# A change to a kernel

A Trainium2 kernel in raw Bass. Each change is traced through the code before it is run; then its result is given, and at the end why.

## The inputs

From the reference program:

~~~python
D_MODEL = 1024
BATCH = 1
SEQ = 256
DEPTH = 1
ATT_HEADS = 8
HEAD_DIM = 64
ATT_WIDTH = ATT_HEADS * HEAD_DIM
MOBA_BLOCK = 256
MOBA_TOPK = 3
MOBA_QCHUNK = 32
REL_BUCKETS = 32
REL_MAX_DIST = 128
SSM_WIDTH = D_MODEL // 2
SSM_GROUP = 16
SSM_GROUPS = SSM_WIDTH // SSM_GROUP
SSM_STATE = 64
DT_MIN = 1e-3
DT_MAX = 1e-1
N_BRANCH = 2
IN_WIDTH = 3 * ATT_WIDTH + SSM_WIDTH + N_BRANCH * D_MODEL
N_EXPERTS = 32
TOP_K = 4
D_FF = D_MODEL
SWIGLU_ALPHA = 1.702
SWIGLU_LIMIT = 7.0
MOE_BLOCK = 256
RMS_EPS = 1e-6
N_MOD = 6
kernel_name = "hybrid_s5_moba_moe_adaln_block"
_drawn_inputs = setup_inputs
def setup_inputs(seed: int = 0) -> dict:
    key = jax.random.key(seed)
    ks = iter(jax.random.split(key, 32))
    f32 = jnp.float32
    L, D, G, P, C = DEPTH, D_MODEL, SSM_GROUPS, SSM_STATE, SSM_GROUP
    def nrm(shape, scale):
        return jax.random.normal(next(ks), shape, f32) * scale
    return {
        "x": nrm((BATCH, SEQ, D), 1.0),
        "c": nrm((BATCH, D), 1.0),
        "rel_bias": nrm((REL_BUCKETS, ATT_HEADS), 0.5),
        "w_ada": nrm((L, D, N_MOD * D), 0.5 * D ** -0.5),
        "b_ada": nrm((L, N_MOD * D), 0.02),
        "g_pre_mix": 1.0 + nrm((L, D), 0.05),
        "g_post_mix": 1.0 + nrm((L, D), 0.05),
        "g_pre_ffn": 1.0 + nrm((L, D), 0.05),
        "g_post_ffn": 1.0 + nrm((L, D), 0.05),
        "w_in": nrm((L, D, IN_WIDTH), D ** -0.5),
        "ssm_a_re": -0.5 + nrm((L, G, P), 0.01),
        "ssm_a_im": math.pi * jnp.arange(P, dtype=f32)[None, None, :] + nrm((L, G, P), 0.01),
        "ssm_log_dt": jax.random.uniform(next(ks), (L, G), f32,
                                         minval=math.log(DT_MIN), maxval=math.log(DT_MAX)),
        "ssm_b_re": nrm((L, G, P, C), (2 * C) ** -0.5),
        "ssm_b_im": nrm((L, G, P, C), (2 * C) ** -0.5),
        "ssm_c_re": nrm((L, G, C, P), (2 * P) ** -0.5 * 4.0),
        "ssm_c_im": nrm((L, G, C, P), (2 * P) ** -0.5 * 4.0),
        "ssm_d": nrm((L, SSM_WIDTH), 1.0),
        "w_glu": nrm((L, SSM_WIDTH, 2 * SSM_WIDTH), SSM_WIDTH ** -0.5),
        "w_ssm_out": nrm((L, SSM_WIDTH, D), SSM_WIDTH ** -0.5),
        "w_att_out": nrm((L, ATT_WIDTH, D), ATT_WIDTH ** -0.5),
        "w_out": nrm((L, D, D), D ** -0.5),
        "w_router": nrm((L, D, N_EXPERTS), D ** -0.5),
        "b_router": nrm((L, N_EXPERTS), 0.01),
        "w_exp_in": nrm((L, N_EXPERTS, D, 2 * D_FF), D ** -0.5),
        "b_exp_in": nrm((L, N_EXPERTS, 2 * D_FF), 0.01),
        "w_exp_out": nrm((L, N_EXPERTS, D_FF, D), D_FF ** -0.5),
        "b_exp_out": nrm((L, N_EXPERTS, D), 0.01),
    }
def setup_inputs(seed=0):
    import zlib
    import numpy as np
    out = dict(_drawn_inputs(seed))
    spreads = {}
    factors = {'g_post_ffn': 4.236,
     'ssm_a_re': 6.972,
     'b_router': 4.014,
     'b_exp_in': 8.0,
     'b_exp_out': 8.0}
    for name, (base, spread) in spreads.items():
        noise = np.random.default_rng([zlib.crc32(name.encode()), seed]).standard_normal(out[name].shape)
        drawn = base * np.exp(spread * noise) if base else spread * noise
        out[name] = __import__('jax').numpy.asarray(drawn.astype(out[name].dtype))
    for name, factor in factors.items():
        out[name] = (out[name] * factor).astype(out[name].dtype)
    return out
~~~

## The kernel

This version passes the check below. Parts that the changes do not touch are left out, as marked.

~~~python
from contextlib import ExitStack
import math
import numpy as np
# ... lines 4 to 9 stand in the diff
ACT = mybir.ActivationFunctionType
AX = mybir.AxisListType.X
P = 128
D = 1024
T = 256
TT = T // P
KD = D // P
# ... lines 17 to 20 left out
GROUPS, GC, GP = 32, 16, 64
ST = GROUPS * GP // P
BUCKETS, MAX_DIST = 32, 128
NE, TOPK, FF = 32, 4, 1024
CAP = P
LIMIT, ALPHA = 7.0, 1.702
EPS = 1e-6
MASKED = -1.0e30
NOWHERE = 1000.0
GELU_C = math.sqrt(2.0 / math.pi)
ROUND = 12582912.0
C_ID, C_ONE, C_TRI, C_IOTA = 0, P, 2 * P, 3 * P
C_EVEN = 4 * P
C_ODD = C_EVEN + 1
C_HOT = C_ODD + 1
N_HOT = 2 * T - 1
C_N = C_HOT + N_HOT
MIX = (["sh1a", "sh1b", "sc1a", "sc1b", "u", "q", "k", "v", "ga0", "ga1",
        "gt1a", "gt1b", "sh2a", "sh2b", "sc2a", "sc2b", "gs0", "gs1", "glu", "ao", "so",
        "gt2a", "gt2b", "wo0", "wo1"])
ADA = ["sh1a", "sh1b", "sc1a", "sc1b", "gt1a", "gt1b", "sh2a", "sh2b", "sc2a", "sc2b", "gt2a", "gt2b"]
# ... lines 42 to 49 stand in the diff
        FILLS.append((name, 0, "dve"))
    elif name in ("glu", "ao"):
        FILLS += [(name, b, "act") for b in range(4)]
# ... lines 53 to 57 left out
def used_up(n):
    return 1 + max(f for f, (name, _, _) in enumerate(FILLS) if name == MIX[n])
# ... lines 60 to 81 left out
class Steps:
    def __init__(self, eng, sem):
        self.eng, self.sem, self.n, self.at = eng, sem, 0, 0
    def do(self, ins):
        ins.then_inc(self.sem, 1)
        self.n += 1
    def settle(self):
        self.eng.wait_ge(self.sem, self.at + self.n)
def build(nc, x, c, rel_bias, w_ada, b_ada, g_pre_mix, g_post_mix, g_pre_ffn, g_post_ffn, w_in,
          ssm_a_re, ssm_a_im, ssm_log_dt, ssm_b_re, ssm_b_im, ssm_c_re, ssm_c_im, ssm_d, w_glu,
          w_ssm_out, w_att_out, w_out, w_router, b_router, w_exp_in, b_exp_in, w_exp_out, b_exp_out,
          const, bias_line, bias_rows, out):
    ctx = ExitStack()
    with ctx:
        def sb(name, shape, dt=F32):
# ... lines 97 to 103 stand in the diff
        row_a = sb("row_a", [P, D])
# ... lines 105 to 113 stand in the diff
        at = [0]
        def carve(n, where=None):
            start = at[0] if where is None else where
            if where is None:
                at[0] += n
                assert at[0] <= 19712
            return work[:, start:start + n]
        ident = cst[:, C_ID:C_ID + P]
        ones = cst[:, C_ONE:C_ONE + P]
        tri = cst[:, C_TRI:C_TRI + P]
        iota = cst[:, C_IOTA:C_IOTA + P]
# ... lines 125 to 135 left out
        ssm_flat = carve(3584)
# ... lines 137 to 139 left out
        attn_flat = carve(2304)
# ... lines 141 to 144 left out
        BT = btct[:, 0:1024].rearrange("p (r j s) -> p r j s", r=2, j=4)
        CT = btct[:, 1024:2048].rearrange("p (r j s) -> p r j s", r=2, j=4)
        row_g2 = btct[:, 0:1024]
        bada = carve(1024).rearrange("p (b n) -> p b n", b=2)
        grow = carve(512)
        cond_b = carve(1024).rearrange("p (k m) -> p k m", k=KD)
        b_in = qk_flat[:, 0:512].rearrange("p (r s c) -> p r s c", r=2, s=ST)
        b_bar = qk_flat[:, 512:1536].rearrange("p (r s c) -> p r s c", r=2, s=ST)
        b_tmp = qk_flat[:, 1536:1792].rearrange("p (s c) -> p s c", s=ST)
# ... lines 154 to 193 stand in the diff
            sm[0] += n
            assert sm[0] <= 640
            return small[:, sm[0] - n:sm[0]]
        vcol = little(60)
        ldt, cond_c, dcol = vcol[:, 0:16], vcol[:, 16:24], vcol[:, 24:28]
        are, aim = vcol[:, 28:44], vcol[:, 44:60]
        ss = little(2)
        ms = little(2)
# ... lines 202 to 207 stand in the diff
        msk = little(64).rearrange("p (a e) -> p a e", a=TT)
        gat = little(64).rearrange("p (a e) -> p a e", a=TT)
        one_hot = little(32)
        top = little(16).rearrange("p (a e) -> p a e", a=TT)
# ... lines 212 to 218 stand in the diff
        bias_out, bias_in = sem("bias_out"), [sem("bias_in0"), sem("bias_in1")]
        moe_in = sem("moe_in")
        fill_done, dve_emptied, act_emptied = sem("fill_done"), sem("dve_emptied"), sem("act_emptied")
        emptied_sem = {"dve": dve_emptied, "act": act_emptied}
        v_step, a_step, g_step = sem("v_step"), sem("a_step"), sem("g_step")
        relb_ready, vrow_ready = sem("relb_ready"), sem("vrow_ready")
        vrow_turned, vcol_ready, cond_ready = sem("vrow_turned"), sem("vcol_ready"), sem("cond_ready")
        dt_ready, theta_ready, sine_ready, gauss = sem("dt_ready"), sem("theta_ready"), sem("sine_ready"), sem("nhalf_ready")
        bc_padded, bc_turned, bc_ready = sem("bc_padded"), sem("bc_turned"), sem("bc_ready")
        bline_done, bline_ready = sem("bline_done"), sem("bline_ready")
        squares, rstd_ready, normed = sem("squares"), sem("rstd_ready"), sem("normed")
        h_turned, hT_ready, rT_ready = sem("h_turned"), sem("hT_ready"), sem("rT_ready")
        bu_done, bu_read, x_ready, y_done = sem("bu_done"), sem("bu_read"), sem("x_ready"), sem("y_done")
        y_read = sem("y_read")
        s_done, logits_ready, exp_done, probs_ready, p_turned, pT_ready = (
            sem("s_done"), sem("logits_ready"), sem("exp_done"), sem("probs_ready"), sem("p_turned"), sem("pT_ready"))
        pv_done, att_ready, max_ready = sem("pv_done"), sem("att_ready"), sem("max_ready")
        gelu_in, gelu_th, gelu_out = sem("gelu_in"), sem("gelu_th"), sem("gelu_out")
        glu_ready, merged_ready = sem("glu_ready"), sem("merged_ready")
        x1_ready = sem("x1_ready")
# ... lines 239 to 260 stand in the diff
        @block.sync
        def _(sp):
            def source(name):
# ... lines 264 to 274 left out
                col = {"q": 0, "k": 1, "v": 2, "u": 3, "ga0": 4, "ga1": 5, "gs0": 6, "gs1": 7}[name] * 512
                return w_in[0][:, col:col + 512], 8
            sp.dma_start(cst[:, :], const[:, 0:C_HOT]).then_inc(const_in, 16)
            sp.dma_start(hot, const[0:BUCKETS + 1, C_HOT:C_N]).then_inc(const_in, 16)
            for n, name in enumerate(MIX):
                s = n % MIX_SLOTS
                if n >= MIX_SLOTS:
# ... lines 282 to 308 stand in the diff
            sp.wait_ge(stored, 16 * TT)
        @block.gpsimd
        def _(pool):
# ... lines 312 to 384 left out
            pool.wait_ge(h_turned, 4)
            for a in range(TT):
                pool.dma_start(xs[:, a, :], x[0, a * P:(a + 1) * P, :]).then_inc(x_again, 16)
# ... lines 388 to 394 stand in the diff
            for n in range(TT):
                root(n, EPS, 4 + n)
            for n in range(TT):
                root(n, EPS, 6 + n)
        @block.tensor
        def _(pe):
            seen = {s: 0 for s in range(MIX_SLOTS)}
            def arrive(name):
                n = MIX.index(name)
                pe.wait_ge(slot_in[n % MIX_SLOTS], 16 * (n // MIX_SLOTS + 1))
# ... lines 405 to 417 left out
            def ada(name):
# ... lines 419 to 422 left out
                for k in range(KD):
                    mm = pe.matmul(b[:, :], cond_b[:, k, :], w[:, k, :], start=k == 0, stop=k == KD - 1)
                mm.then_inc(fill_done, 1)
            def features(name, b, k_n, rhs):
# ... lines 427 to 430 left out
                for m in range(2):
                    col = (2 * b + m) * P
                    for k in range(k_n):
                        mm = pe.matmul(out_b[:, m * T:(m + 1) * T], w[:, k, col:col + P], rhs[:, k, :],
                                       start=k == 0, stop=k == k_n - 1)
                mm.then_inc(fill_done, 1)
            def tokens(name, a, lhs):
# ... lines 438 to 441 left out
                for k in range(KD):
                    mm = pe.matmul(out_b[:, :], lhs[:, k, a * P:(a + 1) * P], w[:, k, :],
# ... lines 444 to 519 left out
            def scores(h):
# ... lines 521 to 526 left out
                for a in range(TT):
                    mm = pe.matmul(o[:, a * P:a * P + (a + 1) * P], qT[r:r + 64, h // 2, a * P:(a + 1) * P],
# ... lines 529 to 532 left out
            for h in range(HEADS):
# ... lines 534 to 538 left out
                for b in range(3):
                    mm = pe.transpose(bank[6 + h % 2][:, b * P:(b + 1) * P], lg_m[h % 2][:, b * P:(b + 1) * P], ident)
# ... lines 541 to 573 left out
            for g in range(4):
                if g == 0:
                    pe.wait_ge(normed, 2 * TT)
                if g >= 2:
                    pe.wait_ge(rT_ready, g - 1)
                for kk in range(2):
                    for a in range(TT):
                        k = 2 * g + kk
                        mm = pe.transpose(bank[6 + g % 2][:, kk * T + a * P:kk * T + (a + 1) * P],
# ... lines 583 to 589 stand in the diff
                              start=k == 0, stop=False)
                mm = pe.matmul(bank[0][:, a * NE:(a + 1) * NE], ones[0:1, :], br[:, :], start=False, stop=True)
            mm.then_inc(logit_done, 1)
            pe.wait_ge(mask_ready, 1)
            pe.matmul(bank[1][:, 0:NE], tri, msk[:, 0, :], start=True, stop=True)
            pe.matmul(bank[1][:, NE:2 * NE], ones, msk[:, 0, :], start=True, stop=False)
            pe.matmul(bank[1][:, NE:2 * NE], tri, msk[:, 1, :], start=False, stop=True)
            pe.matmul(bank[1][:, 2 * NE:3 * NE], ones, msk[:, 0, :], start=True, stop=False)
            pe.matmul(bank[1][:, 2 * NE:3 * NE], ones, msk[:, 1, :], start=False, stop=True).then_inc(rank_done, 1)
            for a in range(TT):
                mm = pe.transpose(bank[2][0:NE, a * P:(a + 1) * P], gat[:, a, :], ident)
            mm.then_inc(gates_turned, 1)
            pe.wait_ge(gT_ready, 1)
            for a in range(TT):
                for n in range(2):
# ... lines 605 to 657 stand in the diff
                up(i, 1)
                if before:
                    for q in range(4):
                        combine(i - 1, q)
                pe.wait_ge(acc_done, 4 * i + 1)
                up(i, 2)
# ... lines 664 to 691 stand in the diff
            act.wait_ge(vcol_ready, 1)
            act.activation(m4[:, 0:8], cond_c, ACT.Tanh, scale=0.5).then_inc(dt_ready, 1)
# ... lines 694 to 698 left out
            act.activation(ec, theta, ACT.Sin, scale=0.5).then_inc(sine_ready, 1)
            act.wait_ge(bline_done, 1)
            act.wait_ge(vrow_turned, 1)
            act.activation(bline, bank[6][0:HEADS, 0:N_HOT], ACT.Copy).then_inc(bline_ready, 1)
# ... lines 703 to 742 left out
            for h in range(HEADS):
                act.wait_ge(max_ready, h + 1)
                lo = lg_m[h % 2]
# ... lines 746 to 772 left out
            for n in range(TT):
                act.activation(junk, y_sb[:, n, :], ACT.Square, accum_out=ss[:, n:n + 1]).then_inc(squares, 1)
                act.wait_ge(squares, TT + n + 1)
            for n in range(TT):
                act.wait_ge(x1_ready, n + 1)
                act.activation(junk, xs[:, n, :], ACT.Square, accum_out=ss[:, n:n + 1]).then_inc(squares, 1)
                act.wait_ge(squares, 2 * TT + n + 1)
            for g in range(4):
                act.wait_ge(h_turned, 4 + g + 1)
                act.activation(rT[:, 2 * g:2 * g + 2, :].rearrange("p k t -> p (k t)"), bank[6 + g % 2][:, :],
                               ACT.Copy).then_inc(rT_ready, 1)
            act.wait_ge(top_ready, 1)
            for a in range(TT):
                act.activation(topx[:, a, 0:TOPK], top[:, a, 0:TOPK], ACT.Exp, bias=ms2[:, a:a + 1],
# ... lines 787 to 821 stand in the diff
                act.wait_ge(squares, 3 * TT + n + 1)
        @block.vector
        def _(dve):
            V = Steps(dve, v_step)
            tt, ts, stt = dve.tensor_tensor, dve.tensor_scalar, dve.scalar_tensor_tensor
            def chain(ins):
                V.do(ins)
                V.settle()
            dve.wait_ge(vec_in, 80)
            dve.tensor_copy(vrow[0:ST, :].rearrange("s (a p) -> s a p", a=2),
                            ldt_in.rearrange("s (a o) -> s a o", o=1).broadcast_to([ST, 2, GP])).then_inc(vrow_ready, 1)
# ... lines 833 to 837 left out
            for k in range(KD):
                last = ts(cond_b[:, k, :], ones, cond_c[:, k:k + 1], 0.5, ALU.mult, ALU.mult)
# ... lines 840 to 1033 left out
            for a in range(TT):
                chain(dve.max_index(idx[:, a, :], top[:, a, :], lgr[:, a, :]))
                last = ts(ms2[:, a:a + 1], top[:, a, 0:1], -1.0, None, ALU.mult)
            last.then_inc(top_ready, 1)
# ... lines 1038 to 1041 left out
            for a in range(TT):
                chain(ts(topx[:, a, 0:TOPK], topx[:, a, 0:TOPK], m2[:, a:a + 1], None, ALU.mult))
                for j in range(TOPK):
                    key = idf[:, a, j:j + 1]
                    if j == 0:
                        chain(ts(msk[:, a, :], iota[:, 0:NE], key, None, ALU.is_equal))
                        chain(ts(gat[:, a, :], iota[:, 0:NE], key, topx[:, a, 0:1], ALU.is_equal, ALU.mult))
                    else:
                        chain(stt(msk[:, a, :], iota[:, 0:NE], key, msk[:, a, :], ALU.is_equal, ALU.add))
# ... lines 1051 to 1123 stand in the diff
                dve.wait_ge(rstd_ready, 3 * TT + a + 1)
                stt(acc[:, a, :], acc[:, a, :], rstd[:, a:a + 1], row_g2, ALU.mult, ALU.mult).then_inc(acc_init, 1)
                dve.wait_ge(acc_init, 2 + a)
                tt(xs[:, a, :], xs[:, a, :], acc[:, a, :], ALU.add).then_inc(out_ready, 1)
# ... lines 1128 to 1147 left out
~~~

## The check

Each version is built for the chip and then run in the instruction-level simulator with its race detector on. The run must end, and the outputs must be finite and agree with the reference within bounds. A version can fail by a data race, a semaphore race, a deadlock, NaN or inf, wrong values, a read of memory that it has not written, or a refusal by the build. The simulator fills memory that was never written with NaN and refuses most reads of bytes that still belong to an earlier tile.

## Change 1, to the kernel above

~~~diff
--- before.py
+++ after.py
@@ -4,6 +4,7 @@
 import concourse.bass as bass
 from concourse import mybir
 F32 = mybir.dt.float32
+F32R = mybir.dt.float32r
 I32 = mybir.dt.int32
 U32 = mybir.dt.uint32
 ALU = mybir.AluOpType
@@ -42,8 +43,11 @@
 G_USERS = [n for n in ADA if n[:2] != "sh"]
 ADA_COL = {n: 512 * (2 * ["sh1", "sc1", "gt1", "sh2", "sc2", "gt2"].index(n[:3]) + (n[3] == "b")) for n in ADA}
 MIX_SLOTS = 4
-SLOTS = 6
 PW = 4096
+HALVES = 12
+HW = 2048
+RAW = 6
+SPLIT = 3
 FILLS = []
 for name in MIX:
     if name in ADA:
@@ -97,7 +101,6 @@
             return ctx.enter_context(nc.sbuf_tensor(name, shape, dt))
         def sem(name):
             return ctx.enter_context(nc.semaphore(name))
-        ring = sb("ring", [P, SLOTS, PW])
         cst = sb("cst", [P, C_HOT])
         xs = sb("xs", [P, TT, D])
         hT = sb("hT", [P, KD, T])
@@ -105,9 +108,29 @@
         row_b = sb("row_b", [P, D])
         row_g = sb("row_g", [P, D])
         small = sb("small", [P, 640])
-        work = sb("work", [P, 19712])
-        flag = sb("flag", [P, 1], I32)
+        flag = sb("flag", [P, 8], I32)
         idx = sb("idx", [P, TT, 8], U32)
+        with ExitStack() as mixer:
+            ring = mixer.enter_context(nc.sbuf_tensor("ring", [P, MIX_SLOTS + 2, PW], F32))
+            work = mixer.enter_context(nc.sbuf_tensor("work", [P, 19712], F32))
+        w_hi = sb("w_hi", [P, SPLIT, HW], F32R)
+        w_lo = sb("w_lo", [P, SPLIT, HW], F32R)
+        w_raw = sb("w_raw", [P, RAW, HW])
+        h2_hi, h2_lo = sb("h2_hi", [P, TT, D], F32R), sb("h2_lo", [P, TT, D], F32R)
+        b1_hl = sb("b1_hl", [2 * NE, 2 * FF], F32R)
+        xe_hi, xe_lo = sb("xe_hi", [P, KD, P], F32R), sb("xe_lo", [P, KD, P], F32R)
+        aT_hi, aT_lo = sb("aT_hi", [P, KD, P], F32R), sb("aT_lo", [P, KD, P], F32R)
+        y_hi, y_lo = sb("y_hi", [P, D], F32R), sb("y_lo", [P, D], F32R)
+        pick = sb("pick", [P, TT, P], F32R)
+        pick_t = sb("pick_t", [P, TT, P], F32R)
+        pickT = sb("pickT", [P, T], F32R)
+        sel = sb("sel", [2 * NE, P], F32R)
+        ident_r = sb("ident_r", [P, P], F32R)
+        gate_hl = sb("gate_hl", [P, TT, 2 * NE, 2], F32R)
+        route = sb("route", [P, 704])
+        gap = sb("gap", [P, 15104 - 14272])
+        sb("row_g2_place", [P, D])
+        tail = sb("tail", [P, 3072])
         psum = ctx.enter_context(nc.psum_tensor("psum", [P, 8, 512], F32))
         bank = [psum[:, i, :] for i in range(8)]
         bu_re, bu_im = psum[:, 0:2, 0:T], psum[:, 0:2, T:2 * T]
@@ -154,40 +177,36 @@
         b_tmp2 = qk_flat[:, 1792:2048].rearrange("p (s c) -> p s c", s=ST)
         c_in = ssm_flat[:, 0:512].rearrange("p (r j s) -> p r j s", r=2, j=4)
         c_pad = ssm_flat[:, 512:1536].rearrange("p (r j s) -> p r j s", r=2, j=4)
-        tab_c = ring[:, 4, :].rearrange("p (s t) -> p s t", s=ST)
-        tab_s = ring[:, 5, :].rearrange("p (s t) -> p s t", s=ST)
+        tab_c = ring[:, MIX_SLOTS, :].rearrange("p (s t) -> p s t", s=ST)
+        tab_s = ring[:, MIX_SLOTS + 1, :].rearrange("p (s t) -> p s t", s=ST)
         tab_1 = ta_flat.rearrange("p (s t) -> p s t", s=ST)
         tab_2 = ao_flat.rearrange("p (s t) -> p s t", s=ST)
         vrow = attn_flat[0:64, 0:P]
         ldt_in = attn_flat[0:ST, 140:142]
         relb = attn_flat[0:BUCKETS + 1, 128:128 + HEADS]
         bline = attn_flat[0:HEADS, 256:256 + N_HOT]
-        junk = attn_flat[:, 1024:2048]
+        junk = ssm_flat[:, 2304:3328]
         hot = ssm_flat[0:BUCKETS + 1, 1600:1600 + N_HOT]
         gv = ssm_flat[:, 0:1024]
         gt_ = ssm_flat[:, 1024:2048]
         gluT = gv.rearrange("p (j t) -> p j t", j=KS)
         rT = ta_flat.rearrange("p (k t) -> p k t", k=KD)
         y_sb = qk_flat.rearrange("p (a n) -> p a n", a=TT)
-        at[0] = 1024
-        acc = carve(2048).rearrange("p (a n) -> p a n", a=TT)
-        b1all = carve(2048)[0:NE, :]
-        xeT = carve(1024).rearrange("p (k s) -> p k s", k=KD)
-        actT = carve(1024).rearrange("p (k s) -> p k s", k=KD)
-        act_t = carve(1024)
-        y_e = carve(1024)
-        g_c, u_c, th_c = carve(512), carve(512), carve(512)
-        pick = carve(256).rearrange("p (a s) -> p a s", a=TT)
-        pickg = carve(256).rearrange("p (a s) -> p a s", a=TT)
-        pickT = carve(256)
-        sel = carve(128)[0:NE, :]
-        wr = carve(256).rearrange("p (k e) -> p k e", k=KD)
-        row_of = carve(130).rearrange("p (a e) -> p a e", a=TT)
-        gate_of = carve(130).rearrange("p (a e) -> p a e", a=TT)
-        b2all = carve(1024)[0:NE, :]
-        gT = carve(T)[0:NE, :]
-        br = carve(NE)[0:1, :]
-        assert at[0] <= 13824
+        acc = hT[:, :, :].rearrange("p k t -> p (k t)").rearrange("p (a n) -> p a n", a=TT)
+        g_c, u_c, th_c = row_a[:, 0:512], row_a[:, 512:1024], row_b[:, 0:512]
+        act_t = row_g[:, :]
+        ro = [0]
+        def routing(n):
+            ro[0] += n
+            assert ro[0] <= 704
+            return route[:, ro[0] - n:ro[0]]
+        wr = routing(256).rearrange("p (k e) -> p k e", k=KD)
+        row_of = routing(130).rearrange("p (a e) -> p a e", a=TT)
+        gT = routing(T)[0:NE, :]
+        br = routing(NE)[0:1, :]
+        sel_table = row_b[0:2 * NE, 512:512 + NE + 1]
+        b1_raw = tail[0:2 * NE, 0:2 * FF]
+        b2all = tail[0:NE, 2 * FF:2 * FF + D]
         h2 = hT[:, :, :].rearrange("p k t -> p (k t)").rearrange("p (a n) -> p a n", a=TT)
         sm = [0]
         def little(n):
@@ -202,6 +221,8 @@
         rstd = little(2)
         nhalf = little(2)
         lam, theta, rho, ec, es, zre, zim, m1, m2, m3, m4 = (little(16) for _ in range(11))
+        gate_s = little(1)
+        two_gates = little(2)
         mx = little(2)
         sums = little(2)
         lgr = little(64).rearrange("p (a e) -> p a e", a=TT)
@@ -212,7 +233,9 @@
         topx = little(16).rearrange("p (a e) -> p a e", a=TT)
         idf = little(16).rearrange("p (a e) -> p a e", a=TT)
         ms2 = little(2)
-        slot_in = [sem(f"slot_in{s}") for s in range(SLOTS)]
+        slot_in = [sem(f"slot_in{s}") for s in range(MIX_SLOTS)]
+        raw_in = [sem(f"raw_in{s}") for s in range(RAW)]
+        hi_ready, lo_ready, w_used = sem("hi_ready"), sem("lo_ready"), sem("w_used")
         const_in, vec_in, x_in, param_in, x_again = sem("const_in"), sem("vec_in"), sem("x_in"), sem("param_in"), sem("x_again")
         bada_in = [sem("bada_in0"), sem("bada_in1")]
         grow_in = sem("grow_in")
@@ -239,22 +262,25 @@
         logit_done, top_ready, topexp, mask_ready, rank_done, route_ready = (
             sem("logit_done"), sem("top_ready"), sem("topexp"), sem("mask_ready"), sem("rank_done"), sem("route_ready"))
         gates_turned, gT_ready, b2_done, acc_init = sem("gates_turned"), sem("gT_ready"), sem("b2_done"), sem("acc_init")
-        sel_ready, pick_ready, pickg_ready = sem("sel_ready"), sem("pick_ready"), sem("pickg_ready")
+        sel_ready, pick_ready, pick_t_ready = sem("sel_ready"), sem("pick_ready"), sem("pick_t_ready")
+        h2_hi_ready, h2_ready, b1_hi_ready, b1_ready = sem("h2_hi_ready"), sem("h2_ready"), sem("b1_hi_ready"), sem("b1_ready")
         up_done, g_ready, gate_th, act_ready = sem("up_done"), sem("g_ready"), sem("gate_th"), sem("act_ready")
-        gather_done, xe_ready = sem("gather_done"), sem("xe_ready")
-        act_turned, actT_ready = sem("act_turned"), sem("actT_ready")
+        gather_hi, gather_lo, xe_hi_ready, xe_ready = sem("gather_hi"), sem("gather_lo"), sem("xe_hi_ready"), sem("xe_ready")
+        act_turned, aT_hi_ready, aT_ready = sem("act_turned"), sem("aT_hi_ready"), sem("aT_ready")
         pick_turned, pickT_ready = sem("pick_turned"), sem("pickT_ready")
-        down_done, ye_ready = sem("down_done"), sem("ye_ready")
+        y_hi_ready, ye_ready = sem("y_hi_ready"), sem("ye_ready")
         comb_done, acc_done = sem("comb_done"), sem("acc_done")
         out_ready, stored = sem("out_ready"), sem("stored")
         def broadcast(vec, n0, n1):
             return vec[0:1, n0:n1].broadcast_to([P, n1 - n0])
-        def moe_source(e, s):
-            if s < 4:
-                col = 512 * (s // 2) + FF * (s % 2)
-                return w_exp_in[0][bass.ds(e, 1), :, col:col + 512].rearrange("o (k p) n -> (o p) k n", p=P)
-            r = 512 * (s - 4)
-            return w_exp_out[0][bass.ds(e, 1), r:r + 512, :].rearrange("o (k p) n -> (o p) k n", p=P)
+        def moe_source(e, hs):
+            if hs < 8:
+                which, rows = hs // 2, 512 * (hs % 2)
+                col = 512 * (which // 2) + FF * (which % 2)
+                return w_exp_in[0][bass.ds(e, 1), rows:rows + 512, col:col + 512].rearrange(
+                    "o (k p) n -> (o p) k n", p=P)
+            rows = 256 * (hs - 8)
+            return w_exp_out[0][bass.ds(e, 1), rows:rows + 256, :].rearrange("o (k p) n -> (o p) k n", p=P)
         def slot(s, k):
             return ring[:, s, :].rearrange("p (k n) -> p k n", k=k)
         block = ctx.enter_context(nc.Block())
@@ -282,27 +308,31 @@
                     sp.wait_ge(fill_done, used_up(n - MIX_SLOTS))
                 src, k = source(name)
                 sp.dma_start(slot(s, k), src.rearrange("(k p) n -> p k n", p=P)).then_inc(slot_in[s], 16)
-            for s in range(SLOTS):
-                if s < MIX_SLOTS:
-                    last = max(n for n in range(len(MIX)) if n % MIX_SLOTS == s)
-                    sp.wait_ge(fill_done, used_up(last))
-                else:
-                    sp.wait_ge(x_ready, 8)
-                sp.dma_start(slot(s, 8 if s < 4 else 4), moe_source(0, s)).then_inc(slot_in[s], 16)
-            def expert_weights(i, e):
-                for s in range(SLOTS):
-                    if s < 4:
-                        sp.wait_ge(up_done, 4 * i + (s - 3))
-                    else:
-                        sp.wait_ge(down_done, 2 * i + (s - 5))
-                    sp.dma_start(slot(s, 8 if s < 4 else 4), moe_source(e, s)).then_inc(slot_in[s], 16)
-            with sp.Fori(1, NE) as i:
-                expert_weights(i, i)
+            def load(e, hs):
+                sp.dma_start(w_raw[:, hs % RAW, :].rearrange("p (k n) -> p k n", k=4 if hs < 8 else 2),
+                             moe_source(e, hs)).then_inc(raw_in[hs % RAW], 16)
+            def stream(i0, i1, e0):
+                with sp.Fori(i0, i1 - 1) as i:
+                    for hs in range(RAW, HALVES + RAW):
+                        sp.wait_ge(lo_ready, i * HALVES + (hs - RAW + 1))
+                        load(i - e0 if hs < HALVES else i - e0 + 1, hs % HALVES)
+                for hs in range(RAW, HALVES):
+                    sp.wait_ge(lo_ready, (i1 - 1) * HALVES + hs - RAW + 1)
+                    load(i1 - 1 - e0, hs)
+            sp.wait_ge(fill_done, used_up(max(n for n in range(len(MIX)) if n % MIX_SLOTS == 3)))
+            load(0, 0)
+            load(0, 1)
+            sp.wait_ge(x_ready, 8)
+            for hs in range(2, RAW):
+                load(0, hs)
+            stream(0, NE, 0)
             sp.wait_ge(route_ready, 1)
             more = sp.value_load(flag[0:1, 0:1], min_val=0, max_val=1)
             with sp.If(more > 0):
-                with sp.Fori(NE, 2 * NE) as i:
-                    expert_weights(i, i - NE)
+                for hs in range(RAW):
+                    sp.wait_ge(lo_ready, NE * HALVES - RAW + hs + 1)
+                    load(0, hs)
+                stream(NE, 2 * NE, NE)
             for a in range(TT):
                 sp.wait_ge(out_ready, a + 1)
                 sp.dma_start(out[0, a * P:(a + 1) * P, :], xs[:, a, :]).then_inc(stored, 16)
@@ -388,7 +418,8 @@
             for n in range(TT):
                 root(n, 4.0 * EPS, 2 + n)
             pool.wait_ge(x1_ready, TT)
-            pool.dma_start(b1all, b_exp_in[0]).then_inc(moe_in, 16)
+            for r in range(2):
+                pool.dma_start(b1_raw[r * NE:(r + 1) * NE, :], b_exp_in[0]).then_inc(moe_in, 16)
             pool.dma_start(b2all, b_exp_out[0]).then_inc(moe_in, 16)
             pool.dma_start(wr, w_router[0].rearrange("(k p) e -> p k e", p=P)).then_inc(moe_in, 16)
             pool.dma_start(br[:, :], b_router).then_inc(moe_in, 16)
@@ -583,7 +614,7 @@
                                           h2[:, a, k * P:(k + 1) * P], ident)
                 mm.then_inc(h_turned, 1)
             pe.wait_ge(rT_ready, 4)
-            pe.wait_ge(moe_in, 64)
+            pe.wait_ge(moe_in, 80)
             for a in range(TT):
                 for k in range(KD):
                     pe.matmul(bank[0][:, a * NE:(a + 1) * NE], rT[:, k, a * P:(a + 1) * P], wr[:, k, :],
@@ -605,53 +636,59 @@
                     mm = pe.matmul(bank[4 + 2 * a + n][:, :], gT[:, a * P:(a + 1) * P], b2all[:, 512 * n:512 * n + 512],
                                    start=True, stop=True)
             mm.then_inc(b2_done, 1)
-            def gather(i):
-                pe.wait_ge(pick_ready, i + 1)
-                pe.wait_ge(acc_done, 4 * i)
+            def gather(i, part, done):
+                if part is h2_hi:
+                    pe.wait_ge(pick_ready, i + 1)
+                else:
+                    pe.wait_ge(xe_hi_ready, i + 1)
                 for k in range(KD):
                     for a in range(TT):
                         mm = pe.matmul(bank[6 + k // 4][:, (k % 4) * P:(k % 4 + 1) * P],
-                                       h2[:, a, k * P:(k + 1) * P], pick[:, a, :], start=a == 0, stop=a == TT - 1)
-                mm.then_inc(gather_done, 1)
-            def arrived(s, i):
-                first = len([n for n in range(len(MIX)) if n % MIX_SLOTS == s]) if s < MIX_SLOTS else 0
-                pe.wait_ge(slot_in[s], i * 16 + 16 * (first + 1))
+                                       part[:, a, k * P:(k + 1) * P], pick[:, a, :], start=a == 0, stop=a == TT - 1)
+                mm.then_inc(done, 1)
+            def products(i, hs, k_n, n_n, x_hi, x_lo, k0, outs, start):
+                pe.wait_ge(lo_ready, i * HALVES + (hs + 1))
+                hi = w_hi[:, hs % SPLIT, :].rearrange("p (k n) -> p k n", k=k_n)
+                lo = w_lo[:, hs % SPLIT, :].rearrange("p (k n) -> p k n", k=k_n)
+                for k in range(k_n):
+                    for w in (hi, lo):
+                        for n in range(n_n):
+                            pe.matmul(outs[n], x_hi[:, k0 + k, :], w[:, k, 512 * n:512 * n + 512],
+                                      start=start and k == 0 and w is hi, stop=False)
+                if hs == 0:
+                    pe.wait_ge(xe_ready, i + 1)
+                for k in range(k_n):
+                    for n in range(n_n):
+                        mm = pe.matmul(outs[n], x_lo[:, k0 + k, :], hi[:, k, 512 * n:512 * n + 512],
+                                       start=False, stop=hs == HALVES - 1 and k == k_n - 1)
+                mm.then_inc(w_used, 1)
             def up(i, s):
-                arrived(s, i)
-                w = slot(s, 8)
+                for part in range(2):
+                    products(i, 2 * s + part, 4, 1, xe_hi, xe_lo, 4 * part, [bank[s]], part == 0)
                 col = 512 * (s // 2) + FF * (s % 2)
-                for k in range(KD):
-                    pe.matmul(bank[s][:, :], xeT[:, k, :], w[:, k, :], start=k == 0, stop=False)
-                pe.matmul(bank[s][:, :], sel, b1all[:, col:col + 512], start=False, stop=True
-                          ).then_inc(up_done, 1)
+                pe.matmul(bank[s], sel[:, :], b1_hl[:, col:col + 512], start=False, stop=True).then_inc(up_done, 1)
             def turn_act(i, half):
-                pe.wait_ge(act_ready, 2 * i + half + 1)
+                pe.wait_ge(act_ready, 2 * i + (half + 1))
                 for k in range(4):
                     mm = pe.transpose(bank[half][:, k * P:(k + 1) * P],
                                       act_t[:, half * 512 + k * P:half * 512 + (k + 1) * P], ident)
                 mm.then_inc(act_turned, 1)
             def down(i, half):
-                pe.wait_ge(actT_ready, 2 * i + half + 1)
-                arrived(4 + half, i)
-                if half == 0:
-                    pe.wait_ge(ye_ready, i + 1)
-                w = slot(4 + half, 4)
-                for k in range(4):
-                    for n in range(2):
-                        mm = pe.matmul(bank[4 + n][:, :], actT[:, 4 * half + k, :], w[:, k, 512 * n:512 * n + 512],
-                                       start=half == 0 and k == 0, stop=half == 1 and k == 3)
-                mm.then_inc(down_done, 1)
+                pe.wait_ge(aT_ready, 2 * i + (half + 1))
+                for part in range(2):
+                    hs = 8 + 2 * half + part
+                    products(i, hs, 2, 2, aT_hi, aT_lo, 2 * (hs - 8), [bank[4], bank[5]], hs == 8)
             def combine(i, q):
                 if q == 0:
                     pe.wait_ge(pickT_ready, i + 2)
                     pe.wait_ge(ye_ready, i + 2)
-                    pe.wait_ge(act_ready, 2 * i + 2)
-                    pe.wait_ge(xe_ready, i + 2)
                 a, n = q // 2, q % 2
-                pe.matmul(bank[(2, 3, 6, 7)[q]][:, :], pickT[:, a * P:(a + 1) * P], y_e[:, 512 * n:512 * n + 512],
-                          start=True, stop=True).then_inc(comb_done, 1)
+                for y in (y_hi, y_lo):
+                    mm = pe.matmul(bank[(2, 3, 6, 7)[q]], pickT[:, a * P:(a + 1) * P], y[:, 512 * n:512 * n + 512],
+                                   start=y is y_hi, stop=y is y_lo)
+                mm.then_inc(comb_done, 1)
             def expert(i, before):
-                pe.wait_ge(xe_ready, i + 1)
+                pe.wait_ge(xe_hi_ready, i + 1)
                 pe.wait_ge(sel_ready, i + 1)
                 pe.wait_ge(pickT_ready, i + 1)
                 up(i, 0)
@@ -664,28 +701,40 @@
                 pe.wait_ge(acc_done, 4 * i + 2)
                 up(i, 3)
                 turn_act(i, 0)
-                gather(i + 1)
+                pe.wait_ge(acc_done, 4 * i + 4)
+                gather(i + 1, h2_hi, gather_hi)
+                pe.wait_ge(ye_ready, i + 1)
                 down(i, 0)
                 turn_act(i, 1)
-                pe.wait_ge(actT_ready, 2 * i + 1)
-                pe.wait_ge(pickg_ready, i + 1)
+                gather(i + 1, h2_lo, gather_lo)
+                pe.wait_ge(pick_t_ready, i + 1)
                 for a in range(TT):
-                    mm = pe.transpose(bank[0][:, a * P:(a + 1) * P], pickg[:, a, :], ident)
+                    pe.matmul(bank[0][:, a * P:(a + 1) * P], pick_t[:, a, :], ident_r[:, :], start=True, stop=True)
+                for a in range(TT):
+                    mm = pe.matmul(bank[0][:, T:T + 2], pick_t[:, a, :],
+                                   gate_hl[:, a, bass.ds(i, 1), :].rearrange("p o g -> p (o g)"),
+                                   start=a == 0, stop=a == TT - 1)
                 mm.then_inc(pick_turned, 1)
                 down(i, 1)
+            def combine_last(i):
+                pe.wait_ge(act_ready, 2 * i + 2)
+                pe.wait_ge(xe_ready, i + 2)
+                for q in range(4):
+                    combine(i, q)
             pe.wait_ge(acc_init, 1)
-            gather(0)
+            pe.wait_ge(h2_ready, 1)
+            gather(0, h2_hi, gather_hi)
+            gather(0, h2_lo, gather_lo)
+            pe.wait_ge(b1_ready, 1)
             with pe.Fori(0, NE) as i:
                 expert(i, True)
-            for q in range(4):
-                combine(NE - 1, q)
+            combine_last(NE - 1)
             pe.wait_ge(route_ready, 1)
             more = pe.value_load(flag[0:1, 0:1], min_val=0, max_val=1)
             with pe.If(more > 0):
                 with pe.Fori(NE, 2 * NE) as i:
                     expert(i, False)
-                    for q in range(4):
-                        combine(i, q)
+                    combine_last(i)
         @block.scalar
         def _(act):
             st = Steps(act, a_step)
@@ -787,35 +836,70 @@
                                accum_out=sums[:, a:a + 1]).then_inc(topexp, 1)
             act.wait_ge(gates_turned, 1)
             act.activation(gT[:, :], bank[2][0:NE, 0:T], ACT.Copy).then_inc(gT_ready, 1)
-            def rows_in(i):
-                act.wait_ge(gather_done, i + 1)
+            act.wait_ge(normed, 2 * TT)
+            act.activation(h2_hi[:, :, :], h2, ACT.Copy).then_inc(h2_hi_ready, 1)
+            act.wait_ge(moe_in, 80)
+            act.wait_ge(logit_done, 1)
+            act.activation(b1_hl[:, :], b1_raw, ACT.Copy).then_inc(b1_hi_ready, 1)
+            def high(i, hs):
+                act.wait_ge(raw_in[hs % RAW], i * 32 + (16 * (hs // RAW) + 16))
+                act.wait_ge(w_used, i * HALVES + (hs + 1))
+                act.activation(w_hi[:, hs % SPLIT, :], w_raw[:, hs % RAW, :], ACT.Copy).then_inc(hi_ready, 1)
+            def rows_in(i, part, done, n_done):
+                act.wait_ge(done, i + 1)
                 for n in range(2):
-                    last = act.activation(xeT[:, 4 * n:4 * n + 4, :].rearrange("p k s -> p (k s)"), bank[6 + n][:, :], ACT.Copy)
-                last.then_inc(xe_ready, 1)
-            def expert(i):
-                for half in range(2):
-                    act.wait_ge(g_ready, 2 * i + half + 1)
-                    act.activation(th_c, g_c, ACT.Tanh, scale=ALPHA / 2).then_inc(gate_th, 1)
-                act.wait_ge(act_turned, 2 * i + 1)
-                act.activation(actT[:, 0:4, :].rearrange("p k s -> p (k s)"), bank[0][:, :], ACT.Copy).then_inc(actT_ready, 1)
-                rows_in(i + 1)
-                act.wait_ge(act_turned, 2 * i + 2)
-                act.activation(actT[:, 4:8, :].rearrange("p k s -> p (k s)"), bank[1][:, :], ACT.Copy).then_inc(actT_ready, 1)
+                    last = act.activation(part[:, 4 * n:4 * n + 4, :].rearrange("p k s -> p (k s)"), bank[6 + n], ACT.Copy)
+                last.then_inc(n_done, 1)
+            def gate_tanh(i, half):
+                act.wait_ge(g_ready, 2 * i + (half + 1))
+                act.activation(th_c, g_c, ACT.Tanh, scale=ALPHA / 2).then_inc(gate_th, 1)
+            def act_high(i, half):
+                act.wait_ge(act_turned, 2 * i + (half + 1))
+                act.activation(aT_hi[:, 4 * half:4 * half + 4, :].rearrange("p k s -> p (k s)"), bank[half], ACT.Copy
+                               ).then_inc(aT_hi_ready, 1)
+            def out_high(i):
+                act.wait_ge(w_used, i * HALVES + (HALVES + SPLIT))
+                act.wait_ge(pickT_ready, i + 2)
+                for n in range(2):
+                    act.activation(y_hi[:, 512 * n:512 * n + 512], bank[4 + n], ACT.Copy, scale=gate_s
+                                   ).then_inc(y_hi_ready, 1)
+            def expert(i, before):
+                high(i, 0)
+                if before:
+                    rows_in(i, xe_lo, gather_lo, xe_ready)
+                high(i, 1)
+                if before:
+                    out_high(i - 1)
+                for hs in range(2, 7):
+                    high(i, hs)
+                gate_tanh(i, 0)
+                for hs in range(7, 10):
+                    high(i, hs)
+                act_high(i, 0)
+                gate_tanh(i, 1)
+                rows_in(i + 1, xe_hi, gather_hi, xe_hi_ready)
+                high(i, 10)
+                high(i, 11)
+                act_high(i, 1)
                 act.wait_ge(pick_turned, i + 1)
                 act.wait_ge(comb_done, 4 * i + 4)
-                act.activation(pickT, bank[0][:, 0:T], ACT.Copy).then_inc(pickT_ready, 1)
-                act.wait_ge(down_done, 2 * i + 2)
-                for n in range(2):
-                    last = act.activation(y_e[:, 512 * n:512 * n + 512], bank[4 + n][:, :], ACT.Copy)
-                last.then_inc(ye_ready, 1)
-            rows_in(0)
+                act.activation(two_gates, bank[0][:, T:T + 2], ACT.Copy, accum_out=gate_s)
+                act.activation(pickT[:, :], bank[0][:, 0:T], ACT.Copy).then_inc(pickT_ready, 1)
+            def expert_last(i):
+                out_high(i)
+                rows_in(i + 1, xe_lo, gather_lo, xe_ready)
+            act.wait_ge(acc_init, 1)
+            act.sem_inc(w_used, SPLIT)
+            rows_in(0, xe_hi, gather_hi, xe_hi_ready)
             with act.Fori(0, NE) as i:
-                expert(i)
+                expert(i, True)
+            expert_last(NE - 1)
             act.wait_ge(route_ready, 1)
             more = act.value_load(flag[0:1, 0:1], min_val=0, max_val=1)
             with act.If(more > 0):
                 with act.Fori(NE, 2 * NE) as i:
-                    expert(i)
+                    expert(i, False)
+                    expert_last(i)
             act.wait_ge(normed, 3 * TT)
             for n in range(TT):
                 act.activation(act_t, acc[:, n, :], ACT.Square, accum_out=ss[:, n:n + 1]).then_inc(squares, 1)
@@ -1051,73 +1135,135 @@
                         chain(ts(one_hot, iota[:, 0:NE], key, topx[:, a, j:j + 1], ALU.is_equal, ALU.mult))
                         chain(tt(gat[:, a, :], gat[:, a, :], one_hot, ALU.add))
             dve.sem_inc(mask_ready, 1)
+            dve.wait_ge(h2_hi_ready, 1)
+            for a in range(TT):
+                last = tt(h2_lo[:, a, :], h2[:, a, :], h2_hi[:, a, :].bitcast(F32), ALU.subtract)
+            last.then_inc(h2_ready, 1)
+            dve.wait_ge(b1_hi_ready, 1)
+            low = slice(NE, 2 * NE)
+            tt(b1_hl[low, :], b1_raw[low, :], b1_hl[low, :].bitcast(F32), ALU.subtract).then_inc(b1_ready, 1)
             dve.wait_ge(rank_done, 1)
-            V.do(dve.memset(gate_of, 0.0))
             V.do(dve.memset(row_of, NOWHERE))
-            V.do(dve.memset(pickT, 0.0))
-            chain(dve.memset(y_e, 0.0))
-            for a in range(TT):
-                chain(ts(row_of[:, a, 0:NE], msk[:, a, :], -NOWHERE, NOWHERE, ALU.mult, ALU.add))
-                chain(tt(row_of[:, a, 0:NE], row_of[:, a, 0:NE], bank[1][:, a * NE:(a + 1) * NE], ALU.add))
+            V.do(dve.memset(gate_s, 0.0))
+            V.do(ts(pickT[:, 0:P], ones, 0.0, None, ALU.mult))
+            V.do(ts(pickT[:, P:T], ones, 0.0, None, ALU.mult))
+            V.do(dve.tensor_copy(ident_r[:, :], ident))
+            V.do(tt(sel_table, ident[0:2 * NE, 0:NE + 1], ident[0:2 * NE, NE:2 * NE + 1], ALU.add))
+            V.settle()
+            dve.wait_ge(gates_turned, 1)
+            for a in range(TT):
+                V.do(ts(gat[:, a, :], gat[:, a, :], 0.5, None, ALU.mult))
+                V.do(ts(row_of[:, a, 0:NE], msk[:, a, :], -NOWHERE, NOWHERE, ALU.mult, ALU.add))
+            V.settle()
+            for a in range(TT):
+                for h in range(2):
+                    V.do(dve.tensor_copy(gate_hl[:, a, h * NE:(h + 1) * NE, 0], gat[:, a, :]))
+                V.do(tt(row_of[:, a, 0:NE], row_of[:, a, 0:NE], bank[1][:, a * NE:(a + 1) * NE], ALU.add))
+            V.settle()
+            for a in range(TT):
+                for h in range(2):
+                    V.do(tt(gate_hl[:, a, h * NE:(h + 1) * NE, 1], gat[:, a, :],
+                            gate_hl[:, a, h * NE:(h + 1) * NE, 0].bitcast(F32), ALU.subtract))
                 V.do(ts(row_of[:, a, NE:2 * NE], row_of[:, a, 0:NE], -float(CAP), None, ALU.add))
-                V.do(ts(gate_of[:, a, 0:NE], gat[:, a, :], 0.5, None, ALU.mult))
-                V.do(ts(gate_of[:, a, NE:2 * NE], gat[:, a, :], 0.5, None, ALU.mult))
             chain(dve.reduce_max(m1[:, 0:1], bank[1][:, 2 * NE:3 * NE], AX))
-            ts(flag[:, :], m1[:, 0:1], float(CAP), None, ALU.is_gt).then_inc(route_ready, 1)
+            ts(flag[:, 0:1], m1[:, 0:1], float(CAP), None, ALU.is_gt).then_inc(route_ready, 1)
+            dve.wait_ge(h2_ready, 1)
             dve.wait_ge(b2_done, 1)
             for q in range(4):
-                last = dve.tensor_copy(acc[:, q // 2, 512 * (q % 2):512 * (q % 2) + 512], bank[4 + q][:, :])
-                V.do(last)
+                V.do(dve.tensor_copy(acc[:, q // 2, 512 * (q % 2):512 * (q % 2) + 512], bank[4 + q][:, :]))
             V.settle()
             dve.sem_inc(pickT_ready, 1)
-            dve.sem_inc(ye_ready, 1)
             dve.sem_inc(acc_init, 1)
-            def rows_of(i):
+            def low_part(i, hs):
+                dve.wait_ge(hi_ready, i * HALVES + (hs + 1))
+                tt(w_lo[:, hs % SPLIT, :], w_raw[:, hs % RAW, :], w_hi[:, hs % SPLIT, :].bitcast(F32), ALU.subtract
+                   ).then_inc(lo_ready, 1)
+            def one_hots(dst, i, ready):
                 for a in range(TT):
-                    last = ts(pick[:, a, :], iota, row_of[:, a, bass.ds(i, 1)], None, ALU.is_equal)
-                last.then_inc(pick_ready, 1)
-            def swiglu(i, half):
-                dve.wait_ge(up_done, 4 * i + 2 * half + 2)
+                    last = ts(dst[:, a, :], iota, row_of[:, a, bass.ds(i, 1)], None, ALU.is_equal)
+                last.then_inc(ready, 1)
+            def clamp(i, half):
+                dve.wait_ge(up_done, 4 * i + (2 * half + 2))
                 ts(g_c, bank[2 * half][:, :], LIMIT, None, ALU.min).then_inc(g_ready, 1)
                 V.do(ts(u_c, bank[2 * half + 1][:, :], LIMIT, -LIMIT, ALU.min, ALU.max))
-                dve.wait_ge(g_ready, 2 * i + half + 1)
+            def times_gate(i, half):
+                dve.wait_ge(g_ready, 2 * i + (half + 1))
                 V.settle()
-                chain(stt(u_c, u_c, 1.0, g_c, ALU.add, ALU.mult))
-                dve.wait_ge(gate_th, 2 * i + half + 1)
+                V.do(stt(u_c, u_c, 1.0, g_c, ALU.add, ALU.mult))
+            def swish(i, half):
+                dve.wait_ge(gate_th, 2 * i + (half + 1))
+                V.settle()
                 stt(act_t[:, 512 * half:512 * half + 512], th_c, 1.0, u_c, ALU.add, ALU.mult).then_inc(act_ready, 1)
-                dve.wait_ge(act_ready, 2 * i + half + 1)
-            def add_up(i):
-                for q in range(4):
-                    v = acc[:, q // 2, 512 * (q % 2):512 * (q % 2) + 512]
-                    dve.wait_ge(comb_done, 4 * i + q + 5)
-                    tt(v, v, bank[(2, 3, 6, 7)[q]][:, :], ALU.add).then_inc(acc_done, 1)
+            def act_low(i, half):
+                dve.wait_ge(aT_hi_ready, 2 * i + (half + 1))
+                v = aT_lo[:, 4 * half:4 * half + 4, :].rearrange("p k s -> p (k s)")
+                hi = aT_hi[:, 4 * half:4 * half + 4, :].rearrange("p k s -> p (k s)")
+                tt(v, bank[half], hi.bitcast(F32), ALU.subtract).then_inc(aT_ready, 1)
+            def out_low(i):
+                for n in range(2):
+                    v = slice(512 * n, 512 * n + 512)
+                    dve.wait_ge(y_hi_ready, 2 * i + (n + 3))
+                    last = stt(y_lo[:, v], bank[4 + n], gate_s, y_hi[:, v].bitcast(F32), ALU.mult, ALU.subtract)
+                last.then_inc(ye_ready, 1)
+            def add_up(i, q):
+                v = acc[:, q // 2, 512 * (q % 2):512 * (q % 2) + 512]
+                dve.wait_ge(comb_done, 4 * i + (q + 5))
+                tt(v, v, bank[(2, 3, 6, 7)[q]][:, :], ALU.add).then_inc(acc_done, 1)
             PER = 4
             def expert(i, e, before):
                 V.at = start + i * PER
                 V.n = 0
-                dve.tensor_copy(sel, ident[0:NE, bass.ds(e, 1)].broadcast_to([NE, P])).then_inc(sel_ready, 1)
-                swiglu(i, 0)
+                dve.tensor_copy(sel[:, :], sel_table[:, bass.ds(e, 1)].broadcast_to([2 * NE, P])).then_inc(sel_ready, 1)
+                low_part(i, 0)
+                low_part(i, 1)
                 if before:
-                    add_up(i - 1)
-                dve.wait_ge(gather_done, i + 1)
-                rows_of(i + 1)
-                for a in range(TT):
-                    last = ts(pickg[:, a, :], iota, row_of[:, a, bass.ds(i, 1)], gate_of[:, a, bass.ds(i, 1)],
-                              ALU.is_equal, ALU.mult)
-                last.then_inc(pickg_ready, 1)
-                swiglu(i, 1)
+                    out_low(i - 1)
+                dve.wait_ge(gather_lo, i + 1)
+                one_hots(pick, i + 1, pick_ready)
+                low_part(i, 2)
+                dve.wait_ge(pickT_ready, i + 1)
+                one_hots(pick_t, i, pick_t_ready)
+                low_part(i, 3)
+                low_part(i, 4)
+                if before:
+                    add_up(i - 1, 0)
+                    add_up(i - 1, 1)
+                low_part(i, 5)
+                if before:
+                    add_up(i - 1, 2)
+                    add_up(i - 1, 3)
+                clamp(i, 0)
+                low_part(i, 6)
+                times_gate(i, 0)
+                low_part(i, 7)
+                swish(i, 0)
+                low_part(i, 8)
+                low_part(i, 9)
+                act_low(i, 0)
+                dve.wait_ge(act_ready, 2 * i + 1)
+                clamp(i, 1)
+                times_gate(i, 1)
+                low_part(i, 10)
+                swish(i, 1)
+                low_part(i, 11)
+                act_low(i, 1)
+                dve.wait_ge(act_ready, 2 * i + 2)
                 assert V.n == PER, V.n
-            rows_of(0)
+            def expert_last(i):
+                out_low(i)
+                for q in range(4):
+                    add_up(i, q)
+            one_hots(pick, 0, pick_ready)
             start = V.n
             with dve.Fori(0, NE) as i:
                 expert(i, i, True)
-            add_up(NE - 1)
+            expert_last(NE - 1)
             dve.wait_ge(route_ready, 1)
             more = dve.value_load(flag[0:1, 0:1], min_val=0, max_val=1)
             with dve.If(more > 0):
                 with dve.Fori(NE, 2 * NE) as i:
                     expert(i, i - NE, False)
-                    add_up(i)
+                    expert_last(i)
             dve.drain()
             dve.sem_inc(normed, TT)
             for a in range(TT):
~~~

### Trace

1. Hunks in order.
   - F32R alias. Constants HALVES=12, HW=2048, RAW=6, SPLIT=3.
   - `flag` becomes `[P,8]`; `ring` and `work` go into a closed `mixer` stack; the new tensors follow.
   - `tab_c`/`tab_s` are renamed views. `junk` moves to `ssm_flat`, `acc` to `hT`, and `g_c,u_c,th_c,act_t` to `row_a/b/g`. `route`, `tail` and `sel_table` appear, with `gate_s` and `two_gates`.
   - Semaphores: `raw_in`, `hi_ready`, `lo_ready`, `w_used` and others.
   - SP streams 12 half-slots per expert. Pool loads `b1_raw` twice; `moe_in` goes to 80.
   - PE: hi/lo gather, products, combine. ACT: high parts. DVE: low parts and reordered expert work.

2. Space, in bytes per partition. `cst` 2056, `xs` 8192, `hT` 8192, three rows 12288, `small` 2560, `flag` 32, `idx` 64: 33384. `ring` 98304 and `work` 78848 give 210536, under about 212,800 (about 208 KiB), so the visible tensors fit. The second set is 98304 for `w_hi+w_lo+w_raw` (24576+24576+49152), then 76800 up to the end of `tail`, less than `work`. It fits.

3. What does the overlay destroy? Reuse from `ring`'s start, which the sizes plainly intend, puts `w_hi` on floats 0..6144, `w_lo` on 6144..12288 and `w_raw` on 12288..24576, which is mix slots 3, 4 and 5. `load(0,0)` and `load(0,1)` lie in slot 3, behind `used_up` of its last user (n=23). Raw slots 2 to 5 lie on the tables, behind `x_ready, 8`. ACT and DVE write `w_hi`/`w_lo` only after `acc_init`, when PE's mix fills are long finished.

4. In `work` floats, `h2_hi` is 0..2048, `h2_lo` ..4096, `b1_hl` ..6144, and `route` 13568..14272. `gap` ends at 15104, and `row_g2_place` is 15104..16128. With the last carves (`btct` 2048, `bada` 1024, `grow` 512, `cond_b` 1024) ending at 19712, `btct` starts at 15104, provided no hidden carve lies among them. So `row_g2` survives under its old name. `tail` covers CT, `bada`, `grow` and part of `cond_b`, and is loaded after `x1_ready`; `gt2a/b` precede `wo0/wo1` in MIX, so those reads are over. ACT writes `h2_hi` after `gates_turned`, and `rT` is last read before that. The hidden `ssm_flat` views that could meet the new `junk` are in left-out lines.

5. `acc` shares bytes with `h2`. Can it overwrite h2 too soon? Readers are PE transposes, ACT (`h2_hi_ready`) and DVE's subtract. DVE has `wait_ge(h2_ready, 1)` and `b2_done` before its copies. That order is enforced.

6. First values. `pickT` is zeroed from `ones`; `gate_s` by memset. Does trip 0 read `y_hi` unwritten? `out_high(-1)` waits `w_used` 3 (ACT's own `sem_inc`) and `pickT_ready` 1, and reads banks 4 and 5, which hold b2 products. Multiplied by zero, it writes `y_hi`; `out_low(-1)` waits `y_hi_ready` 1 and 2 and raises `ye_ready` to 1. `combine(-1)` waits `ye_ready` 1. All bytes are written and finite.

7. Weight ring. `high(i,hs)` waits `w_used` 12i+hs+1; less the seed 3, that is products through hs-3, the previous user of the split slot. `raw_in` waits: hs=0 gives 32i+16, hs=6 gives 32i+32. SP waits `lo_ready` 12i+hs-5 before reloading, and `lo_ready` follows `hi_ready`, so both readers are finished. At i=31 the six-load tail issues hs 6..11. The spill pass reloads at 384-6+hs+1. No slot has two DMAs in flight. PE's first `w_used` increment depends on ACT's high parts, which follow the `sem_inc`.

8. Deadlock, trip i.
   - PE: hs0..3, combine(i-1), hs4,5, hs6,7, turn 0, gather hi, hs8,9, turn 1, gather lo, pick, hs10,11.
   - DVE's add 0/1 precede low 5, and combine needs only low 3. High 7 needs product 4, after one `acc_done`. High 9 needs product 6, after the second.
   - `act_high(i,0)` needs swish 0 and up 3, both behind low 7.
   - High 10 and 11 need products 7 and 8. Product 8 is in `down(i,0)`, which needs lows 8 and 9 and `act_low(i,0)`, all earlier on DVE.
   - `clamp(i,1)` comes before low 10, and `gate_tanh(i,1)` before high 10. No cycle is found.
   - Middle trip i=16: PE waits `ye_ready` 17; DVE has raised it once in each of trips 0..16. At i=32, `expert_last(31)` makes `ye_ready` 33 and `xe_ready` 33, which meet the waits.

9. PSUM banks.
   - Bank 0: `up(i,0)` waits `pickT_ready` i+1, ACT's read of the old contents. The pick products come after `down(i,0)`, whose `aT_ready` covers both readers of turn 0.
   - Bank 1: `aT_ready` of the previous half 1.
   - Banks 2 and 3: the in-loop combine lost its `act_ready` wait, but `ye_ready` follows `clamp(i-1,1)` on strictly FIFO DVE; `up(i,2)` and `up(i,3)` wait `acc_done`.
   - Banks 6 and 7: combine follows the `xe_ready` wait in hs 0; gather hi waits `acc_done` 4i+4; gather lo waits `xe_hi_ready`.
   - Banks 4 and 5: `ye_ready` i+1 before `down`. `out_low` waits per n, so DVE and ACT never share one.

10. Does `start` break accumulation in bank 0? The Trainium skill's PSUM page says a first matmul clears the bank's bits, not its data. The transposes at 0:128 and 128:256 are complete single products; the gate group opens last and adds a=1 undisturbed.

11. Remaining hazards.
    - `pick` is rewritten after `gather_lo`, `pick_t` after `pickT_ready` i+1, `sel` after DVE saw `up_done` 4i+4.
    - `th_c`, `u_c`, `g_c` are rewritten after the `act_ready` wait.
    - `y_hi` and `gate_s` are rewritten behind `comb_done` 4i+4. `gate_s` is read on ACT after `pickT_ready` from the following ACT instruction, and the Trainium skill's PSUM page calls that queue strict FIFO.
    - V.n: two steps per half, 4=PER.
    - `row_of` has 65 columns, so index 64 is NOWHERE. `gate_hl` index reaches 63.

12. Operands and arithmetic. Each F32R matmul pairs F32R with F32R, and every F32R byte is written by ACT or DVE, never by DMA. DVE input pairs start in one quadrant (`low` is 32 on both). `sel_table` column e has ones in rows e and 32+e, matching hi and lo rows of `b1_hl`. Only lo×lo is dropped. `gat` is halved after `gates_turned`, so the b2 gates stay whole. The Trainium skill does not say whether a two-column F32R moving operand has a further rule.

13. Weighing: no fault is found in the printed lines. The riskiest new access is the combine into banks 2, 3, 6 and 7 with its waits thinned; `pe.wait_ge(ye_ready, i + 2)` together with the `xe_ready` wait inside `products` closes it. What remains open is F32R build rules and hidden views under `junk`. The forecast is a pass.

Verdict before the run: it passes the check (chance of passing: 77 in 100).

### Result

The version passed the check.

## Why change 1 passed

A near version failed with a data race:

~~~text
RaceCondition: Single-core race (core 0)
WRITE(route) without proper synchronization with prior op WRITE(route) which is DVE instruction #453, but this WRITE is only synchronized with DVE instructions through #449.
Prior Instruction I-3350 : DVE Memset wait:S[rank_done]>=1 out=[dt.float32@route_set+256:[[704, 128], [1, 130]]] mode=Const constant=1148846080  update:S[v_step]++1
[cut]
~~~

From that version to this one:

~~~diff
--- before.py
+++ after.py
@@ -1150,4 +1150,6 @@
             V.do(dve.tensor_copy(ident_r[:, :], ident))
             V.do(tt(sel_table, ident[0:2 * NE, 0:NE + 1], ident[0:2 * NE, NE:2 * NE + 1], ALU.add))
+            V.settle()
+            dve.wait_ge(gates_turned, 1)
             for a in range(TT):
                 V.do(ts(gat[:, a, :], gat[:, a, :], 0.5, None, ALU.mult))
~~~

The place that the near run shows to be breakable is the DVE routing setup, where single `chain` steps became batches of `V.do` closed by one `V.settle()`. `V.do(dve.memset(row_of, NOWHERE))` writes both token tiles of `row_of`; the next loop writes `row_of[:, a, 0:NE]` again. The `V.settle()` after `sel_table` makes DVE wait on `v_step` for every step so far, the memset included.

The near version lacks that settle. Its message names the prior op as the `Memset` to `route_set+256` (elements, the 256 of `wr`; 130 wide, so `row_of`) and says the later write was synchronised only through #449 while the memset is #453. The later write is the `ts` on `row_of` with `-NOWHERE, NOWHERE`: in the printed code it is the only other write to those bytes before the next `V.settle()`. The rule, that two DVE writes to the same bytes need proper synchronization between them (a wait or an explicit drain), is read from the message; the skill page on VectorE measures only the read-after-write case. The earlier kernel had `chain(dve.memset(y_e, 0.0))` there, which settled the memset.

The other added line, `dve.wait_ge(gates_turned, 1)`, guards the halving of `gat` against PE's transposes. That order already follows, since ACT waits `gates_turned` before raising `h2_hi_ready`, on which DVE waited earlier. Dropping it alone: not run.

The trace in hindsight. The forecast was right. Steps 7 to 9 decided it, closing the weight ring, the cross-engine order and the thinned combine waits. The trace never examined the order of the steps inside the batched DVE setup, the point the near run shows to be breakable; steps 6, 11 and 12 check only values set there and the `gates_turned` wait. Steps 3 and 4 rested on the allocator reusing `ring`'s start and on no hidden carve, and step 4 left `junk` to left-out lines. The pass settles, for the simulator, those overlays, the hidden views under `junk` and the F32R build rules, the two-column moving operand included; it settles nothing about a chip.

To carry over. When one-at-a-time `chain` steps on VectorE are regrouped into batches, list each buffer in which the same bytes are written twice, such as a memset followed by a partial overwrite, and check that a settle (or another covering wait or an explicit drain) stands between the two writes.
